# A change to a kernel

A Trainium2 kernel in raw Bass. Each change is traced through the code before it is run; then its result is given, and at the end why.

## The inputs

From the reference program:

~~~python
D_MODEL = 1024
BATCH = 1
SEQ = 512
DEPTH = 2
N_EVEN = (DEPTH + 1) // 2
N_ODD = DEPTH // 2
MLA_HEADS = 8
MLA_Q_RANK = 384
MLA_KV_RANK = 256
MLA_NOPE = 64
MLA_ROPE = 32
MLA_V = 64
MLA_QK = MLA_NOPE + MLA_ROPE
Q_BLOCK = 128
RET_HEADS = 8
RET_DK = 64
RET_DV = 64
RET_CHUNK = 128
RET_DECAY_BASE = 5.0
GLA_HEADS = 4
GLA_DK = 128
GLA_DV = 256
GLA_GATE_RANK = 16
GLA_TAU = 16.0
GLA_CHUNK = 64
D_FF = 2816
CONV_W = 3
ROPE_THETA = 10000.0
EPS = 1e-6
EVEN_SPLIT = (MLA_Q_RANK, MLA_KV_RANK, MLA_ROPE,
              RET_HEADS * RET_DK, RET_HEADS * RET_DK, RET_HEADS * RET_DV, RET_HEADS * RET_DV)
EVEN_IN = MLA_Q_RANK + MLA_KV_RANK + MLA_ROPE + 2 * RET_HEADS * RET_DK + 2 * RET_HEADS * RET_DV
EVEN_OUT = MLA_HEADS * MLA_V + RET_HEADS * RET_DV
ODD_SPLIT = (GLA_HEADS * GLA_DK, GLA_HEADS * GLA_DK, GLA_HEADS * GLA_DV, GLA_HEADS * GLA_DV,
             GLA_GATE_RANK, GLA_GATE_RANK)
ODD_OUT = GLA_HEADS * GLA_DV
D_MIX = D_MODEL
FOX_HEADS = 8
N_GROUPS = 4
def setup_inputs(seed=0):
    out = dict(first_inputs(seed))
    for name, value in second_inputs(seed + 1).items():
        if name != "x":
            out[name + "_2"] = value
    return out
def setup_inputs(seed=0):
    import zlib
    import numpy as np
    out = dict(_drawn_inputs(seed))
    spreads = {}
    factors = {'mla_q_norm': 8.0,
     'mla_kv_norm': 8.0,
     'mla_q_head_norm': 8.0,
     'mla_k_head_norm': 8.0,
     'ret_out_norm': 13.175,
     'gla_b_gate_fwd': 2.996,
     'gla_b_gate_bwd': 3.142,
     'gla_out_norm': 12.255,
     'ffn_conv_b': 2.75,
     's5_a_re_2': 64.0,
     's5_a_im_2': 31.928,
     's5_log_dt_2': 36.304,
     's5_b_re_2': 45.888,
     's5_b_im_2': 49.872,
     's5_c_re_2': 48.296,
     's5_c_im_2': 51.496,
     's5_b_glu_2': 200.0,
     'mlstm_conv_b_2': 48.455,
     'mlstm_i_bias_2': 64.0,
     'moe_b_group_2': 27.109,
     'moe_b_expert_2': 27.149,
     'ffn_norm': 4.205}
    for name, (base, spread) in spreads.items():
        noise = np.random.default_rng([zlib.crc32(name.encode()), seed]).standard_normal(out[name].shape)
        drawn = base * np.exp(spread * noise) if base else spread * noise
        out[name] = jnp.asarray(drawn.astype(out[name].dtype))
    for name, factor in factors.items():
        out[name] = (out[name] * factor).astype(out[name].dtype)
    return out
~~~

## The kernel

This version passes the check below. Parts that the changes do not touch are left out, as marked.

~~~python
from contextlib import ExitStack
import numpy as np
import concourse.bass as bass
from concourse import mybir
ALU = mybir.AluOpType
ACT = mybir.ActivationFunctionType
F32 = mybir.dt.float32
F16 = mybir.dt.float16
U32 = mybir.dt.uint32
I32 = mybir.dt.int32
AX = mybir.AxisListType.X
MUL, ADD, SUB, MAX, MIN = ALU.mult, ALU.add, ALU.subtract, ALU.max, ALU.min
S = 512
# ... lines 14 to 52 left out
WEIGHTS = (
    ("w_in_even", 22, 8), ("w_out_even", 8, 8), ("w_up0", 44, 8), ("w_down0", 8, 22),
    ("w_odd_qk", 9, 8), ("w_odd_v", 16, 8), ("w_out_odd", 8, 8), ("w_up1", 44, 8), ("w_down1", 8, 22),
    ("w_in_even_2", 16, 8), ("w_glu", 4, 4), ("w_out_even_2", 8, 8), ("w_in_odd_2", 32, 8), ("w_out_odd_2", 8, 8),
)
KTS = {name: kt for name, _, kt in WEIGHTS}
PER = {name: min(4, SLOT // (kt * 128)) for name, _, kt in WEIGHTS}
PER["w_odd_qk"] = 3
CHUNKS = [(name, t, min(t + PER[name], nt), kt) for name, nt, kt in WEIGHTS for t in range(0, nt, PER[name])]
FIRST = {}
for _i, _c in enumerate(CHUNKS):
    FIRST.setdefault(_c[0], _i)
def place(name, t):
    return FIRST[name] + t // PER[name], t % PER[name]
class Sig:
    def __init__(self, sem):
        self.sem, self.n, self.at = sem, 0, {}
    def up(self, *event):
        self.n += 1
        self.at[event] = self.n
        return self.sem, 1
# ... lines 74 to 77 left out
    def mark(self, *event):
        self.at[event] = self.n
    def past(self, *event):
        return self.sem, self.at[event]
# ... lines 82 to 84 left out
    def past(self, *event):
        return self.sem, 0
# ... lines 87 to 94 left out
    def wait_ge(self, sem, value):
        if self.seen.get(id(sem), 0) < value:
            self.seen[id(sem)] = value
            self.e.wait_ge(sem, value)
class Parts:
    def __init__(self, hi, lo, inv, sig, tag, inv_at, hi_sig=None):
        self.hi, self.lo, self.inv, self.sig, self.tag, self.inv_at = hi, lo, inv, sig, tag, inv_at
        self.hi_sig = hi_sig
    def ready(self, c):
        return self.sig.past("lo", self.tag, c)
    def hi_ready(self, c):
        return self.hi_sig.past("hi", self.tag, c) if self.hi_sig else self.ready(c)
class Kernel:
# ... lines 108 to 121 left out
        self.PB = [ctx.enter_context(nc.psum_tensor(f"PB{i}", [128, S], F32)) for i in range(8)]
# ... lines 123 to 133 left out
    def s(self, name):
        if name not in self.sigs:
            if name not in self.sems:
                self.sems[name] = self.ctx.enter_context(self.nc.semaphore(name))
            self.sigs[name] = self.kind(self.sems[name])
        return self.sigs[name]
# ... lines 140 to 142 left out
        for name, sig in old.items():
# ... lines 144 to 155 left out
    def quarters(self, i):
        _, t0, t1, kt = CHUNKS[i]
        n, j = (t1 - t0) * kt * 32, i % 2
        raw = [self.raw[:, j, n * q:n * q + n] for q in range(4)]
        hi = [self.WS[:, j, 0, n * q:n * q + n] for q in range(4)]
        lo = [self.WS[:, j, 1, n * q:n * q + n] for q in range(4)]
# ... lines 162 to 165 left out
    def weights(self, i):
        _, t0, t1, kt = CHUNKS[i]
        return [self.WS[:, i % 2, h, 0:(t1 - t0) * kt * 128].rearrange("p (t k c) -> p t k c", t=t1 - t0, k=kt)
                for h in range(2)]
# ... lines 170 to 175 left out
        sig = self.s(f"dve_{stage}")
        return Parts(self.as_hi, self.as_lo, self.sc[:, 41:42], sig, tag, sig.past("inv", tag), self.s(f"act_{stage}"))
def sp_load(k, e, w, i):
    if i >= len(CHUNKS):
        return
    name, t0, t1, kt = CHUNKS[i]
    out = k.raw[:, i % 2, 0:(t1 - t0) * kt * 128].rearrange("p (t n) -> p t n", t=t1 - t0)
    if i >= 2:
        w.wait_ge(*k.s("dve_split").past("lo", i - 2, 3))
# ... lines 185 to 191 left out
def act_squares(k, e, w, i):
    if i < len(CHUNKS):
        for q in range(4):
            act_square(k, e, w, i, q)
def pool_sum(k, e, w, i):
    if i >= len(CHUNKS):
# ... lines 198 to 210 left out
def dve_scale(k, e, w, i):
    if i >= len(CHUNKS):
        return
    _, ar, tot, s, inv, tmp = k.split_cols(i)
    sig = k.s("dve_split")
# ... lines 216 to 219 left out
def act_hi_quarter(k, e, w, i, q):
    _, raw, hi, _ = k.quarters(i)
    _, _, _, s, _, _ = k.split_cols(i)
    w.wait_ge(*k.s("dve_split").past("scale", i))
    if i >= 2:
        w.wait_ge(*k.s("pe_tile").past("chunk", i - 2))
    e.activation(hi[q], raw[q], ACT.Identity, scale=s).then_inc(*k.s("act_split").up("hi", i, q))
def act_hi(k, e, w, i):
    if i < len(CHUNKS):
        for q in range(4):
            act_hi_quarter(k, e, w, i, q)
def dve_lo_quarter(k, e, w, i, q):
    _, raw, hi, lo = k.quarters(i)
    _, _, _, s, _, _ = k.split_cols(i)
    w.wait_ge(*k.s("act_split").past("hi", i, q))
    e.scalar_tensor_tensor(lo[q], raw[q], s, hi[q], MUL, SUB).then_inc(*k.s("dve_split").up("lo", i, q))
def dve_lo(k, e, w, i):
    if i < len(CHUNKS):
        w.wait_ge(*k.s("dve_split").past("scale", i))
        for q in range(4):
            dve_lo_quarter(k, e, w, i, q)
def act_ahead(k, e, w, name, t):
    i, q = place(name, t)
    if q == 0:
        act_squares(k, e, w, i + 1)
    if q == 1 or CHUNKS[i][2] - CHUNKS[i][1] == 1:
        act_hi(k, e, w, i + 1)
def pool_ahead(k, e, w, name, tiles):
    for t in tiles:
        i, q = place(name, t)
        if q == 0:
            pool_sum(k, e, w, i + 1)
def dve_tile_scale(k, e, w, name, t, act):
    i, _ = place(name, t)
    _, _, _, _, inv, _ = k.split_cols(i)
    w.wait_ge(*act.inv_at)
    w.wait_ge(*k.s("dve_split").past("scale", i))
    e.tensor_tensor(k.tile_scale(i), inv, act.inv, MUL).then_inc(*k.s("dve_split").up("sc", i))
def dve_ahead(k, e, w, name, t, act):
    i, q = place(name, t)
    if q == 0:
        dve_tile_scale(k, e, w, name, t, act)
        dve_scale(k, e, w, i + 1)
    if q == 1 or CHUNKS[i][2] - CHUNKS[i][1] == 1:
        dve_lo(k, e, w, i + 1)
def sp_ahead(k, e, w, name, tiles):
    for t in tiles:
        i, q = place(name, t)
        if q == 0:
            sp_load(k, e, w, i + 3)
def pe_tile(k, e, w, name, t, act, bank, first):
    i, q = place(name, t)
    kt = CHUNKS[i][3]
    wh, wl = k.weights(i)
    sig = k.s("pe_tile")
    w.wait_ge(*k.s("dve_split").past("lo", i, q if CHUNKS[i][2] - CHUNKS[i][1] == 4 else 3))
    def low(c):
        if first:
            w.wait_ge(*act.ready(c))
        return e.matmul(bank, wh[:, q, c, :], act.lo[c], start=False, stop=c == kt - 1)
    for c in range(kt):
        if first:
            w.wait_ge(*act.hi_ready(c))
        e.matmul(bank, wh[:, q, c, :], act.hi[c], start=c == 0, stop=False)
        e.matmul(bank, wl[:, q, c, :], act.hi[c], start=False, stop=False)
        if c:
# ... lines 286 to 291 stand in the diff
    wh, wl = k.weights(i)
    sig = k.s("pe_tile")
    out = bank.rearrange("p (a c) -> p a c", a=4)
    c = slice(128 * q, 128 * q + 128)
    w.wait_ge(*k.s("dve_split").past("lo", i, 3))
    for d in range(KT):
        if first:
            w.wait_ge(*act.ready(d))
        e.matmul(out, act.hi[d][:, c], wh[:, :, d, :], start=d == 0, stop=False)
        e.matmul(out, act.hi[d][:, c], wl[:, :, d, :], start=False, stop=False)
        m = e.matmul(out, act.lo[d][:, c], wh[:, :, d, :], start=False, stop=d == KT - 1)
    m.then_inc(*sig.up(name, t0, q))
    if q == 3:
        sig.mark("chunk", i)
def pe_warm(k, e, out, n):
    for _ in range(n):
        e.matmul(out, k.cst("ones"), k.cst("ones"), start=True, stop=True, skip_group_check=True)
def act_evac(k, e, w, name, t, q=None):
    i, _ = place(name, t)
    w.wait_ge(*k.s("pe_tile").past(name, t, *(() if q is None else (q,))))
    w.wait_ge(*k.s("dve_split").past("sc", i))
    return k.tile_scale(i)
def act_rstd(k, e, w, out, src, n, eps, *event, sig):
    e.activation(out, src, ACT.Ln, scale=1.0 / n, bias=eps).then_inc(*sig.up("ln", *event))
    w.wait_ge(*sig.now())
    e.activation(out, out, ACT.Exp, scale=-0.5).then_inc(*sig.up(*event))
def act_root(e, x, n, eps, sig, *event):
    e.activation(x, x, ACT.Sqrt, scale=1.0 / n, bias=eps).then_inc(*sig.up("root", *event))
def act_square_sum(k, e, w, i, a, *event):
    w.wait_ge(*k.s("act_junk").now())
    e.activation(k.junk[:, 0:S], a, ACT.Square, accum_out=k.small[:, 256 + i:257 + i]).then_inc(*k.s("act_junk").up(*event))
def dve_norm(k, e, w, stage, name, tmp):
    v, a = k.s(f"dve_{stage}"), k.s(f"act_{stage}")
    w.wait_ge(*a.past("rstd", "norm"))
    for i in range(KT):
        if i >= 2:
            w.wait_ge(*a.past("hi", "norm", i - 2))
            w.wait_ge(*v.past("lo", "norm", i - 2))
        e.scalar_tensor_tensor(tmp[i % 2], k.x[i], k.col(name, i), tmp[2], MUL, MUL).then_inc(*v.up("h", "norm", i))
        if i >= 1:
            dve_norm_lo(k, e, w, stage, tmp, i - 1)
    dve_norm_lo(k, e, w, stage, tmp, KT - 1)
def dve_norm_lo(k, e, w, stage, tmp, i):
    v, a = k.s(f"dve_{stage}"), k.s(f"act_{stage}")
    which = NORM_GAIN[stage]
# ... lines 337 to 365 left out
        e.activation(hi[i], src, ACT.Identity, scale=k.sc[:, 40:41]).then_inc(*a.up("hi", tag, i))
# ... lines 367 to 371 left out
        e.scalar_tensor_tensor(lo[i], src, k.sc[:, 40:41], hi[i], MUL, SUB).then_inc(*v.up("lo", tag, i))
# ... lines 373 to 378 left out
def pe_out(k, e, w, stage, name, act, then, free, tile=pe_tile, warm=0):
# ... lines 380 to 398 left out
def act_out(k, e, w, stage, name, then):
    v, a = k.s(f"dve_{stage}"), k.s(f"act_{stage}")
    for t in range(8):
# ... lines 402 to 407 left out
        elif then == "sum":
# ... lines 409 to 423 left out
def dve_out(k, e, w, stage, name, act, then):
    v = k.s(f"dve_{stage}")
    for t in range(8):
        i, q = place(name, t)
# ... lines 428 to 442 left out
def setup_sp(k, e, w):
# ... lines 444 to 449 left out
    for q in range(4):
        e.dma_start(k.quarters(0)[1][q], k.ins[CHUNKS[0][0]][q].rearrange("p k c -> p (k c)")).then_inc(*k.s(f"first{q}").dma("w"))
# ... lines 452 to 483 left out
def even0_tiles(k):
    class At:
# ... lines 486 to 504 left out
        low, den = ([[k.small[:, a + 2 * u + i:a + 2 * u + i + 1] for i in range(2)] for u in range(2)] for a in (168, 172))
# ... lines 506 to 521 left out
def even0_pe(k, e, w):
    m, p, a, v, g = even0_tiles(k), k.s("pe_even0"), k.s("act_even0"), k.s("dve_even0"), k.s("pool_even0")
    PB = k.PB
# ... lines 525 to 534 left out
    for t in range(4):
        pe_tile(k, e, w, "w_in_even", t, act, PB[t][:, :], t == 0)
# ... lines 537 to 540 left out
    for t in range(8, 12):
        w.wait_ge(*a.past("rows", t - 8))
        pe_tile(k, e, w, "w_in_even", t, act, PB[t % 4][:, :], False)
# ... lines 544 to 551 left out
    for t in range(12, 22):
        w.wait_ge(*a.past("evac", t - 4))
        pe_tile(k, e, w, "w_in_even", t, act, PB[t % 4][:, :], False)
# ... lines 555 to 603 left out
    def queries(j):
        if j >= 2:
            w.wait_ge(*v.past("qmul", j - 2))
        elif j == 0:
# ... lines 608 to 617 left out
    def turned(what, j):
# ... lines 619 to 622 left out
        elif what == "k":
            w.wait_ge(*a.past("kT", j - 2, 1))
        elif j < 2:
# ... lines 626 to 714 left out
def even0_act(k, e, w):
    m, p, a, v, g = even0_tiles(k), k.s("pe_even0"), k.s("act_even0"), k.s("dve_even0"), k.s("pool_even0")
    PB, H = k.PB, k.h
# ... lines 718 to 789 left out
    for i in range(5):
# ... lines 791 to 800 left out
        if i > 0:
            w.wait_ge(*k.s("pe_tile").past("w_in_even", 21))
# ... lines 803 to 830 left out
    def prob(n, u):
# ... lines 832 to 836 left out
        e.activation(m.prob[u][n % 3], PB[MLA_SCORE[n % 2][u]][:, :], ACT.Exp, scale=-1.0, bias=m.low[u][n % 2],
# ... lines 838 to 908 left out
def even0_dve(k, e, w):
    m, p, a, v, g = even0_tiles(k), k.s("pe_even0"), k.s("act_even0"), k.s("dve_even0"), k.s("pool_even0")
    PB, H = k.PB, k.h
# ... lines 912 to 917 left out
        e.scalar_tensor_tensor(k.as_lo[i], m.h0[i], k.sc[:, 64:65], k.as_hi[i], MUL, SUB).then_inc(*v.up("lo", "norm", i))
# ... lines 919 to 1084 left out
    def top(n, u):
# ... lines 1086 to 1088 left out
        e.tensor_reduce(m.low[u][n % 2], PB[MLA_SCORE[n % 2][u]][:, :], AX, MIN).then_inc(*v.up("top", n, u))
# ... lines 1090 to 1130 left out
def even0_pool(k, e, w):
# ... lines 1132 to 1137 left out
    w.wait_ge(*k.s("pe_tile").past("w_in_even", 21))
# ... lines 1139 to 1147 left out
        stage, before = f"ffn{layer}", ("even0", "odd0")[layer]
        up, down = f"w_up{layer}", f"w_down{layer}"
# ... lines 1150 to 1154 left out
        hi = [k.t(i).bitcast(F16)[:, 0:S] for i in range(FF)]
        lo = [k.t(i).bitcast(F16)[:, S:2 * S] for i in range(FF)]
        then = "sum" if layer else "rms"
    sig = k.s(f"dve_{At.stage}")
# ... lines 1159 to 1319 left out
        e.tensor_tensor(z5.t2, l2i, l1r, MUL).then_inc(*v.up("s5_l3", 1))
        e.tensor_tensor(l3r, l2r, l1r, MUL).then_inc(*v.up("s5_l3", 2))
        e.tensor_tensor(l3i, l2r, l1i, MUL).then_inc(*v.up("s5_l3", 3))
        w.wait_ge(*v.now())
        e.tensor_tensor(l3r, l3r, z5.t1, SUB).then_inc(*v.up("s5_l3", 4))
        e.tensor_tensor(l3i, l3i, z5.t2, ADD).then_inc(*v.up("s5_lam", 3))
        w.wait_ge(*v.now())
        e.tensor_tensor(z5.t1, l2r, l2r, MUL).then_inc(*v.up("s5_l4", 0))
        e.tensor_tensor(z5.t2, l2i, l2i, MUL).then_inc(*v.up("s5_l4", 1))
        e.scalar_tensor_tensor(l4i, l2r, 2.0, l2i, MUL, MUL).then_inc(*v.up("s5_l4", 2))
        w.wait_ge(*v.now())
        e.tensor_tensor(l4r, z5.t1, z5.t2, SUB).then_inc(*v.up("s5_lam", 4))
    if t - 1 in S5_TURNS:
        s = S5_TURNS[t - 1]
        w.wait_ge(*p.past("s5_turn", s, 1))
        e.tensor_copy(z5.driveT[1][s], k.PB[5 + 2 * (s % 2)][:, :]).then_inc(*v.up("s5_turn", s))
    if t == S5_KERN + 1:
        w.wait_ge(*p.past("s5_kern"))
        e.tensor_copy(z5.kern, k.PB[4][:, :]).then_inc(*v.up("s5_kern"))
def s5_pool(k, e, w):
    z5 = s5_at(k)
    w.wait_ge(*k.s("pe_odd0").past("total", 7))
    e.dma_start(z5.br, k.ins["s5_br"]).then_inc(*k.s("in_s5_b").dma("re"))
    e.dma_start(z5.bi, k.ins["s5_bi"]).then_inc(*k.s("in_s5_b").dma("im"))
    e.dma_start(z5.out[0][0], k.ins["s5_cr"]).then_inc(*k.s("in_s5_c").dma("re"))
    e.dma_start(z5.out[1][0], k.ins["s5_ci"]).then_inc(*k.s("in_s5_c").dma("im"))
def ffn_sp(k, e, w, layer):
    m = ffn_at(k, layer)
    sp_ahead(k, e, w, m.up, range(2 * FF))
    sp_ahead(k, e, w, m.down, range(8))
def ffn_pool(k, e, w, layer):
    m = ffn_at(k, layer)
    if layer:
        e.dma_start(k.wf[:, :], k.ins["w_fox_f"]).then_inc(*k.s("in_fox_f").dma("w"))
        s5_pool(k, e, w)
    for g, tiles in enumerate((range(2 * EARLY), range(2 * EARLY, 2 * FF))):
        pool_ahead(k, e, w, m.up, tiles)
        w.wait_ge(*k.s(f"dve_{m.stage}").past("sum", "hid", g))
        e.partition_all_reduce(k.small[:, 289:290], k.small[:, 288:289], 128, bass.bass_isa.ReduceOp.add).then_inc(
            *k.s(f"pool_{m.stage}").up("total", "hid", g))
    pool_ahead(k, e, w, m.down, range(8))
def ffn_pe(k, e, w, layer):
    m = ffn_at(k, layer)
    v = k.s(f"dve_{m.stage}")
    act = k.normed_parts(m.stage, 2 * layer + 1)
# ... lines 1365 to 1371 stand in the diff
        w.wait_ge(*v.past("hid", FF - 1))
        if layer:
            w.wait_ge(*k.s("act_ffn1").past("s5_turn", 0))
    pe_out(k, e, w, m.stage, m.down, m.parts, m.then, free, pe_down, 10)
def pe_down(k, e, w, name, t, act, bank, first):
    i, _ = place(name, t)
    wh, wl = k.weights(i)
    sig, late = k.s("pe_tile"), k.PB[LATE_BANKS[t % 2]][:, :]
    w.wait_ge(*k.s("dve_split").past("lo", i, 3))
    for c in range(FF):
        out = bank if c < EARLY else late
        if first:
            w.wait_ge(*act.hi_ready(c))
        if c == EARLY and t >= 2:
            w.wait_ge(*act.sig.past("out", t - 2))
        if c == EARLY and first:
            pe_warm(k, e, late[:, 0:128], 6)
        e.matmul(out, wh[:, 0, c, :], act.hi[c], start=c in (0, EARLY), stop=False)
        e.matmul(out, wl[:, 0, c, :], act.hi[c], start=False, stop=False)
        if first:
            w.wait_ge(*act.ready(c))
        x = e.matmul(out, wh[:, 0, c, :], act.lo[c], start=False, stop=c in (EARLY - 1, FF - 1))
        if c == EARLY - 1:
            x.then_inc(*sig.up(name, t, "early"))
    x.then_inc(*sig.up(name, t))
    sig.mark("chunk", i)
def ffn_act(k, e, w, layer):
    m = ffn_at(k, layer)
    v, a = k.s(f"dve_{m.stage}"), k.s(f"act_{m.stage}")
    if layer:
        z5 = s5_at(k)
        e.activation(z5.dt, k.col("log_dt", n=16), ACT.Exp).then_inc(*a.up("s5_dt"))
    w.wait_ge(*k.s(f"pe_{m.before}").past("total", 7))
    act_rstd(k, e, w, m.tmp[2], k.PB[3][:, :], D, k.col("eps6"), "rstd", "norm", sig=a)
    act_norm(k, e, w, m.stage, m.tmp)
    if layer:
        w.wait_ge(*v.past("s5_mag"))
        e.activation(z5.mag, z5.mag, ACT.Exp).then_inc(*a.up("s5_mag"))
    def hi(i):
        g = int(i >= EARLY)
        w.wait_ge(*v.past("inv", "hid", g))
        if i >= 3:
            w.wait_ge(*v.past("lo", "hid", i - 3))
        e.activation(m.hi[i], m.hid[i], ACT.Identity, scale=m.s[g]).then_inc(*a.up("hi", "hid", i))
    for t in range(2 * FF):
# ... lines 1417 to 1439 left out
def ffn_dve(k, e, w, layer):
# ... lines 1441 to 1460 left out
        e.scalar_tensor_tensor(m.lo[i], m.hid[i], m.s[int(i >= EARLY)], m.hi[i], MUL, SUB).then_inc(*v.up("lo", "hid", i))
    for t in range(2 * FF):
        i, b = t // 2, k.PB[t % 4]
        c, tap = m.cv[i % 3], m.tap[(t // 4) % 2]
        if t % 4 == 0:
            dve_tile_scale(k, e, w, m.up, t, act)
            src = k.cols[:, COL[f"cw{layer}"][0]:COL[f"cw{layer}"][0] + 3 * FF].rearrange("p (j t) -> p j t", j=3)
            w.wait_ge(*k.s("dve_split").past("sc", place(m.up, t)[0]))
            e.tensor_scalar(tap, src[:, :, i:i + 2], k.tile_scale(place(m.up, t)[0]), None, MUL).then_inc(*v.up("taps", t // 4))
# ... lines 1470 to 1475 left out
            dve_scale(k, e, w, place(m.up, t)[0] + 1)
        if t % 4 == 1:
            dve_lo(k, e, w, place(m.up, t)[0] + 1)
# ... lines 1479 to 1501 left out
def dve_down(k, e, w, m):
    v = k.s(f"dve_{m.stage}")
    for t in range(8):
        dve_ahead(k, e, w, m.down, t, m.parts)
        i, out = place(m.down, t)[0], k.x[t]
# ... lines 1507 to 1510 left out
        w.wait_ge(*k.s("pe_tile").past(m.down, t, "early"))
        w.wait_ge(*k.s("dve_split").past("sc", i))
        e.scalar_tensor_tensor(out, k.PB[OUT_BANKS[t % 4]][:, :], k.tile_scale(i), out, MUL, ADD).then_inc(*v.up("early", t))
        w.wait_ge(*k.s("pe_tile").past(m.down, t))
# ... lines 1515 to 1517 left out
def odd0_at(k):
    class At:
# ... lines 1520 to 1531 left out
        chunk = [k.t(37), k.t(38)]
# ... lines 1533 to 1538 left out
        hi, lo = [x.bitcast(F16)[:, 0:S] for x in gr], [x.bitcast(F16)[:, S:2 * S] for x in gr]
    sig = k.s("dve_odd0")
# ... lines 1541 to 1551 left out
    return k.PB[b[0 if q in (1, 2) else 1]][:, 256 * (q // 2):256 * (q // 2) + 256]
# ... lines 1553 to 1562 left out
              (1, 5): [(3, 7, 1)]}
def gates_at(table, place, gate):
    for h, s, *one in table.get(place, ()):
        for d in one or range(2):
            gate(h, s, d)
def odd0_sp(k, e, w):
    sp_ahead(k, e, w, "w_odd_qk", range(9))
    sp_ahead(k, e, w, "w_odd_v", range(16))
    sp_ahead(k, e, w, "w_out_odd", range(8))
def odd0_pe(k, e, w):
    m, p, a, v, g = odd0_at(k), k.s("pe_odd0"), k.s("act_odd0"), k.s("dve_odd0"), k.s("pool_odd0")
    PB = k.PB
    act = k.normed_parts("odd0", 2)
    def gate(h, s, d):
        z, ab, tb = gate_banks(h, s)
        if s == 0:
            w.wait_ge(*k.s("in_gate").past("w"))
            w.wait_ge(*a.past("qk", 0))
            if h:
                w.wait_ge(*a.past("abs", h - 1, d))
            e.matmul(PB[z[d]][:, :], m.wg[:, d, 128 * h:128 * h + 128], m.ga, start=True, stop=True).then_inc(*p.up("z", h, d))
        if s == 6:
            w.wait_ge(*g.past("k", h, d))
            if d == 1:
                w.wait_ge(*v.past("at", h, 0))
            elif h == 2:
                w.wait_ge(*a.past("r", 12))
            elif h:
                w.wait_ge(*v.past("at", h - 1, 1))
            for q in range(4):
                c = slice(128 * q, 128 * q + 128)
                x = e.matmul(PB[ab][:, c], m.kc[h][d][:, c], m.qc[d][:, c], start=True, stop=True)
            x.then_inc(*p.up("A", h, d))
        if s == 7:
            w.wait_ge(*g.past("kd", h, d))
            if d == 1:
                w.wait_ge(*a.past("kdn", h, 0))
            elif h == 2:
                w.wait_ge(*a.past("r", 13))
            elif h:
                w.wait_ge(*a.past("kdn", h - 1, 1))
            for q in range(4):
                c = slice(128 * q, 128 * q + 128)
                x = e.transpose(PB[tb][:, c], m.bb[h % 2][d][:, c], k.cst("ident"))
            x.then_inc(*p.up("T", h, d))
# ... lines 1608 to 1614 stand in the diff
            w.wait_ge(*(a.past("v", 0, q) if n else a.past("qk", 8 if q == 0 else 4 + q)))
            pe_rows(k, e, w, "w_odd_v", 4 * n, q, act, PB[q][:, :], False)
            gates_at(GATES_V, 4 * n + q, gate)
    for t in range(8, 16):
        w.wait_ge(*(a.past("v", 1, t - 8) if t < 12 else a.past("r", t - 4)))
        pe_tile(k, e, w, "w_odd_v", t, act, PB[t % 4][:, :], False)
        gates_at(GATES_R, t, gate)
    def intra(h):
        w.wait_ge(*v.past("at", h, 1))
        w.wait_ge(*a.past("v", 1, 3))
        if h == 0:
            w.wait_ge(*a.past("r", 15))
            w.wait_ge(*a.past("abs", 3, 0))
        elif h == 1:
            w.wait_ge(*a.past("kdn", 1, 1))
        else:
            w.wait_ge(*v.past("head", h - 2, 1))
        for q in (1, 2, 0, 3):
            x = e.matmul(gla_out(k, h, q), m.at[h % 2][:, 128 * q:128 * q + 128], m.gv[:, q, 256 * h:256 * h + 256], start=q < 2,
                         stop=False, skip_group_check=True)
        x.then_inc(*p.up("intra", h))
    def state(h, n):
        for d in range(2):
            w.wait_ge(*a.past("kdn", h, d))
            if (h, n) == (0, 0):
                w.wait_ge(*(a.past("abs", 3, 1) if d else a.past("r", 14)))
            elif (h, n) == (2, 1):
                w.wait_ge(*v.past("inv", "mix"))
                w.wait_ge(*(a.past("kdn", 3, 1) if d else v.past("at", 3, 1)))
            else:
                w.wait_ge(*v.past("S", *gla_state_past(h, n), d))
        for d in range(2):
            c = n if d == 0 else 7 - n
            r0, q = 64 * (c % 2), c // 2
            e.matmul(PB[gla_state(h, n, d)][:, 0:256], m.kc[h][d][r0:r0 + 64, 128 * q:128 * q + 128],
                     m.gv[r0:r0 + 64, q, 256 * h:256 * h + 256], start=True, stop=True, skip_group_check=True).then_inc(
                *p.up("state", h, n, d))
    def inter(h, n):
        for d in range(2):
            w.wait_ge(*v.past("S", h, n - 1, d))
            w.wait_ge(*g.past("qb", h, d))
        for d in range(2):
            c = n if d == 0 else 7 - n
            r0, q = 64 * (c % 2), c // 2
            e.matmul(gla_out(k, h, q)[r0:r0 + 64, :], m.qb[h][d][:, 64 * c:64 * c + 64], m.sst[d][(n + 1) % 2], start=False,
# ... lines 1660 to 1682 left out
    def free(bank):
        if bank == 4:
            w.wait_ge(*v.past("head", 2, 1))
        elif bank == 5:
# ... lines 1687 to 1689 left out
    def channels(t, bank, first, last):
        i, q = place("w_out_odd", t)
        wh, wl = k.weights(i)
        w.wait_ge(*k.s("dve_split").past("lo", i, 3))
        for c in range(first, last):
            w.wait_ge(*m.parts.ready(c))
            e.matmul(bank, wh[:, q, c, :], m.hi[c], start=c == 0, stop=False)
            e.matmul(bank, wh[:, q, c, :], m.lo[c], start=False, stop=False)
            x = e.matmul(bank, wl[:, q, c, :], m.hi[c], start=False, stop=c == KT - 1)
        if last == KT:
            x.then_inc(*k.s("pe_tile").up("w_out_odd", t))
    def tile(k, e, w, name, t, act, bank, first):
# ... lines 1702 to 1708 left out
        else:
            pe_tile(k, e, w, name, t, act, bank, False)
    pe_out(k, e, w, "odd0", "w_out_odd", m.parts, "rms", free, tile)
def odd0_act(k, e, w):
    m, p, a, v, g = odd0_at(k), k.s("pe_odd0"), k.s("act_odd0"), k.s("dve_odd0"), k.s("pool_odd0")
    PB, H = k.PB, k.h
# ... lines 1715 to 1717 left out
    def gate(h, s, d):
# ... lines 1719 to 1730 left out
        if s == 3:
# ... lines 1732 to 1737 left out
            if h == 2:
                w.wait_ge(*k.s("pe_tile").past("w_odd_v", 15))
# ... lines 1740 to 1750 left out
    for t in range(9):
        act_ahead(k, e, w, "w_odd_qk", t)
        sc = act_evac(k, e, w, "w_odd_qk", t)
# ... lines 1754 to 1813 left out
def odd0_dve(k, e, w):
    m, p, a, v, g = odd0_at(k), k.s("pe_odd0"), k.s("act_odd0"), k.s("dve_odd0"), k.s("pool_odd0")
    PB, H = k.PB, k.h
    act = k.normed_parts("odd0", 2)
    dve_norm(k, e, w, "odd0", "mix_odd", m.tmp)
    def gate(h, s, d):
# ... lines 1820 to 1827 left out
        if s == 2:
            w.wait_ge(*a.past("ln", h, d))
            w.wait_ge(*v.past("min", h, d))
            w.wait_ge(*g.past("chunk"))
            e.tensor_tensor(bb, bb, ax, SUB).then_inc(*v.up("gate", h, d))
            w.wait_ge(*v.now())
            if d == 0:
                e.tensor_tensor_scan(ax, m.chunk[0], bb, 0.0, MUL, ADD).then_inc(*v.up("b", h, d))
            else:
                e.tensor_tensor_scan(ax[:, ::-1], m.chunk[1][:, ::-1], bb[:, ::-1], 0.0, MUL, ADD).then_inc(*v.up("b", h, d))
# ... lines 1838 to 1849 left out
    for t in range(9):
        dve_ahead(k, e, w, "w_odd_qk", t, act)
        if t % 3 == 0:
            i = place("w_odd_qk", t)[0]
            w.wait_ge(*k.s("dve_split").past("sc", i))
# ... lines 1855 to 1873 left out
        e.scalar_tensor_tensor(m.lo[i], H[i], k.sc[:, 40:41], m.hi[i], MUL, SUB).then_inc(*v.up("lo", "mix", i))
    for h in range(4):
        for n in range(8):
            for d in range(2):
# ... lines 1878 to 1882 left out
                if n == 0:
                    if h:
                        w.wait_ge(*p.past("inter", h - 1, 7, d))
                    w.wait_ge(*k.s("pe_tile").past("w_odd_v", 15))
                    e.tensor_copy(new, ps).then_inc(*v.up("S", h, n, d))
                elif n < 7:
# ... lines 1889 to 1892 left out
                    e.scalar_tensor_tensor(new, old, m.dec[h][d][:, c:c + 1], ps, MUL, ADD).then_inc(*v.up("S", h, n, d))
# ... lines 1894 to 1912 left out
def odd0_pool(k, e, w):
# ... lines 1914 to 1916 left out
    pool_ahead(k, e, w, "w_odd_qk", range(1))
    for d in range(2):
        e.memset(m.at[d], 0.0).then_inc(*g.up("cleared"))
        e.memset(m.chunk[d], 1.0).then_inc(*g.up("ones", d))
        edge = 0 if d == 0 else 63
        w.wait_ge(*g.now())
        e.memset(m.chunk[d][:, edge:S:64], 0.0).then_inc(*g.up("chunk"))
    def gate(h, s, d):
# ... lines 1925 to 1932 left out
        if s == 5:
# ... lines 1934 to 1937 left out
            if h == 2:
                w.wait_ge(*k.s("pe_tile").past("w_odd_v", 15))
# ... lines 1940 to 1943 left out
    for t in range(9):
        if t:
            pool_ahead(k, e, w, "w_odd_qk", [t])
# ... lines 1947 to 2043 left out
def even1_at(k):
    class At:
# ... lines 2046 to 2054 left out
        low, den, inv = ([k.small[:, a + 4 * i:a + 4 * i + 4] for i in range(2)] for a in (224, 248, 312))
# ... lines 2056 to 2060 left out
        hi = [k.t(i).bitcast(F16)[:, 0:S] for i in (36, 37, 39)] + k.as_hi[3:]
        lo = [k.t(i).bitcast(F16)[:, S:2 * S] for i in (36, 37, 39)] + k.as_lo[3:]
    sig = k.s("dve_even1")
# ... lines 2064 to 2102 left out
def even1_sp(k, e, w):
# ... lines 2104 to 2108 left out
    for h in range(8):
# ... lines 2110 to 2112 left out
        elif h == 0:
# ... lines 2114 to 2121 left out
    w.wait_ge(*k.s("pe_tile").past("w_glu", 3))
# ... lines 2123 to 2127 left out
def even1_pe(k, e, w):
    m, z5 = even1_at(k), s5_at(k)
    p, a, v, g = k.s("pe_even1"), k.s("act_even1"), k.s("dve_even1"), k.s("pool_even1")
    PB = k.PB
# ... lines 2132 to 2137 left out
    for t in range(4):
        if t == 3:
            w.wait_ge(*v.past("fox_z"))
        pe_tile(k, e, w, "w_in_even_2", t, act, PB[t][:, :], t == 0)
# ... lines 2142 to 2156 left out
    for t in range(4, 12):
        w.wait_ge(*a.past("evac", t - 4))
        pe_tile(k, e, w, "w_in_even_2", t, act, PB[t % 4][:, :], False)
# ... lines 2160 to 2217 left out
    def gate(t):
# ... lines 2219 to 2223 left out
        pe_tile(k, e, w, "w_glu", t, m.glu, PB[GLU_BANKS[t]][:, :], t == 0)
# ... lines 2225 to 2242 left out
    def free(bank):
        if bank in FOX_OUT:
            w.wait_ge(*v.past("divide", 6 + FOX_OUT.index(bank)))
        elif bank in FOX_TURN:
# ... lines 2247 to 2250 left out
    def tile(k, e, w, name, t, act, bank, first):
        i, q = place(name, t)
        wh, wl = k.weights(i)
        w.wait_ge(*k.s("dve_split").past("lo", i, 3))
        for n, c in enumerate(MIX_ORDER):
            if first and n == 4:
                back(3)
            if first:
                w.wait_ge(*act.ready(c))
            e.matmul(bank, wh[:, q, c, :], act.hi[c], start=n == 0, stop=False)
            e.matmul(bank, wh[:, q, c, :], act.lo[c], start=False, stop=False)
            x = e.matmul(bank, wl[:, q, c, :], act.hi[c], start=False, stop=n == KT - 1)
        x.then_inc(*k.s("pe_tile").up(name, t))
        if q == CHUNKS[i][2] - CHUNKS[i][1] - 1:
            k.s("pe_tile").mark("chunk", i)
    pe_out(k, e, w, "even1", "w_out_even_2", m.parts, "mean", free, tile)
    pe_layernorm(k, e, w, 0)
def even1_act(k, e, w):
    m, z5 = even1_at(k), s5_at(k)
    p, a, v, g = k.s("pe_even1"), k.s("act_even1"), k.s("dve_even1"), k.s("pool_even1")
    PB = k.PB
    act_parts(k, e, w, "even1", "x", k.x, k.as_hi)
    w.wait_ge(*k.s("pe_tile").past("w_down1", 7))
# ... lines 2274 to 2315 left out
    out = place("w_out_even_2", 0)[0]
# ... lines 2317 to 2324 left out
    def prob(h, i):
# ... lines 2326 to 2331 left out
        e.activation(m.prob[i][:, 0:n], PB[fox_score_bank(h, i)][:, 0:n], ACT.Exp, scale=-1.0,
                     bias=m.low[h % 2][:, i:i + 1], accum_out=m.den[h % 2][:, i:i + 1]).then_inc(*a.up("prob", h, i))
# ... lines 2334 to 2347 left out
    def hi(c):
        if c < 3:
            w.wait_ge(*p.past("observe", 3))
        elif c == 3:
            w.wait_ge(*k.s("pe_tile").past("w_glu", 3))
# ... lines 2353 to 2355 left out
        e.activation(m.hi[c], m.mix[c], ACT.Identity, scale=m.s[1]).then_inc(*a.up("hi", "mix", c))
# ... lines 2357 to 2394 left out
def even1_dve(k, e, w):
    m, z5 = even1_at(k), s5_at(k)
    p, a, v, g = k.s("pe_even1"), k.s("act_even1"), k.s("dve_even1"), k.s("pool_even1")
    PB = k.PB
# ... lines 2399 to 2454 left out
    i = place("w_in_even_2", 4)[0]
    w.wait_ge(*k.s("dve_split").past("sc", i))
# ... lines 2457 to 2470 left out
    def top(h, i):
# ... lines 2472 to 2475 left out
        e.tensor_reduce(m.low[h % 2][:, i:i + 1], PB[fox_score_bank(h, i)][:, 0:n], AX, MIN).then_inc(*v.up("top", h, i))
# ... lines 2477 to 2499 left out
    def glu_scale():
        w.wait_ge(*g.past("total", "mix"))
        scale_of(e, w, v, m.totals, 18, k.sc[:, 88:90], k.sc[:, 90:92], m.tmp, "inv", "mix")
        i = place("w_glu", 0)[0]
        _, _, _, _, inv, _ = k.split_cols(i)
        w.wait_ge(*k.s("dve_split").past("scale", i))
        w.wait_ge(*v.past("inv", "mix"))
        e.tensor_tensor(k.tile_scale(i), inv, m.glu.inv, MUL).then_inc(*k.s("dve_split").up("sc", i))
    def glu_lo(c):
        w.wait_ge(*a.past("hi", "y", c))
        e.scalar_tensor_tensor(k.as_lo[c], m.ys[c], m.s[0], k.as_hi[c], MUL, SUB).then_inc(*v.up("lo", "y", c))
    def lo(c):
        w.wait_ge(*a.past("hi", "mix", c))
        e.scalar_tensor_tensor(m.lo[c], m.mix[c], m.s[1], m.hi[c], MUL, SUB).then_inc(*v.up("lo", "mix", c))
    for i in range(4):
        top(0, i)
    out = place("w_out_even_2", 0)[0]
# ... lines 2517 to 2547 left out
def even1_pool(k, e, w):
# ... lines 2549 to 2551 left out
    w.wait_ge(*k.s("pe_tile").past("w_down1", 7))
# ... lines 2553 to 2558 left out
    pool_sum(k, e, w, place("w_out_even_2", 0)[0])
# ... lines 2560 to 2571 left out
def moe_slots(k, layer):
    i = place(LAST_OUT[layer], 7)[0]
# ... lines 2574 to 2594 left out
def sp_moe_fourth(k, e, w, layer):
    i = place(LAST_OUT[layer], 7)[0]
    if i + 1 < len(CHUNKS):
        w.wait_ge(*k.s("dve_split").past("lo", i + 1, 3))
    w.wait_ge(*k.s("dve_split").past("lo", i, 3))
    w.wait_ge(*k.s("pe_tile").past("chunk", i))
# ... lines 2601 to 2620 left out
        both = k.T[:, 49, 194:258].rearrange("p (q e) -> p q e", q=4)
# ... lines 2622 to 2627 left out
        before = k.T[:, 46, 384:448].rearrange("p (q e) -> p q e", q=4)
# ... lines 2629 to 2645 left out
def moe_sp(k, e, w, layer):
# ... lines 2647 to 2669 left out
    sp_load(k, e, w, place(LAST_OUT[layer], 7)[0] + 3)
# ... lines 2671 to 2681 left out
def moe_pe(k, e, w, layer):
    m = moe_at(k, layer)
    p, a, v, g = (k.s(f"{n}_{m.stage}") for n in ("pe", "act", "dve", "pool"))
    PB = k.PB
# ... lines 2686 to 2739 left out
    def down_lone():
# ... lines 2741 to 2751 left out
        p.mark("down", b, 0)
        p.mark("down", b, 1)
    def up(b):
        for u in range(2):
            w.wait_ge(*k.s(f"in_up{slot(b, u)}" if experts(b) else f"in_more_up{slot(b, u)}").past(layer, b))
        w.wait_ge(*a.past("turn", b))
        w.wait_ge(*v.past("turn", b))
        if b >= 2:
            w.wait_ge(*v.past("hid", b - 2))
        for c in range(KT):
            for u in range(2):
                r = slice(64 * u, 64 * u + 64)
                x = e.matmul(PB[2 + b % 2][r, :], m.xT[b % 2][:, 128 * c + 64 * u:128 * c + 64 * u + 64],
                             m.gu[slot(b, u)][:, 512 * c:512 * c + 512], start=c == 0, stop=c == KT - 1,
                             skip_group_check=True)
        x.then_inc(*p.up("up", b))
# ... lines 2768 to 2774 left out
    def down(b):
# ... lines 2776 to 2790 left out
        p.mark("down", b)
# ... lines 2792 to 2797 left out
    for b in range(NB):
# ... lines 2799 to 2809 left out
        elif b > 0:
# ... lines 2811 to 2825 left out
def moe_act(k, e, w, layer):
    m = moe_at(k, layer)
    p, a, v, g = (k.s(f"{n}_{m.stage}") for n in ("pe", "act", "dve", "pool"))
    PB = k.PB
# ... lines 2830 to 2867 left out
    for b in range(NB):
# ... lines 2869 to 2873 left out
        elif b > 0:
# ... lines 2875 to 2877 left out
    def weigh(q):
        w.wait_ge(*k.s(f"in_y{2 * q}").past(layer))
        w.wait_ge(*v.past("weights"))
# ... lines 2881 to 2905 left out
def moe_dve(k, e, w, layer):
    m = moe_at(k, layer)
    p, a, v, g = (k.s(f"{n}_{m.stage}") for n in ("pe", "act", "dve", "pool"))
    PB = k.PB
# ... lines 2910 to 2937 left out
    e.tensor_tensor(m.both, pairs[0], pairs[1], ADD).then_inc(*v.up("both"))
    w.wait_ge(*v.now())
    e.tensor_tensor(m.before[:, 1, :], m.both[:, 0, :], m.both[:, 1, :], ADD).then_inc(*v.up("before", 1))
    e.tensor_copy(m.before[:, 0, :], m.both[:, 0, :]).then_inc(*v.up("before", 0))
    w.wait_ge(*v.now())
    e.tensor_tensor(m.before[:, 2, :], m.before[:, 1, :], m.both[:, 2, :], ADD).then_inc(*v.up("before", 2))
    w.wait_ge(*v.now())
    e.tensor_tensor(m.before[:, 3, :], m.before[:, 2, :], m.both[:, 3, :], ADD).then_inc(*v.up("before", 3))
# ... lines 2946 to 2972 left out
    for j, x in enumerate(pairs):
        e.tensor_tensor(x, x, m.at, MUL).then_inc(*v.up("place", j))
# ... lines 2975 to 2989 left out
    def ids(b0, b1):
        w.wait_ge(*p.past("ids", b1))
        e.tensor_scalar(m.x_i[:, b0:b1], PB[7][:, b0:b1], 2048.0, None, ADD).then_inc(*v.up("ids", b0))
        for b in range(b0, b1):
            v.mark("ids", b)
# ... lines 2995 to 3029 left out
    e.tensor_tensor(m.w2, m.w1, m.den, MUL).then_inc(*v.up("weights"))
# ... lines 3031 to 3045 left out
    for b in range(NB):
# ... lines 3047 to 3053 left out
        elif b > 0:
# ... lines 3055 to 3066 left out
        elif b < 5:
# ... lines 3068 to 3133 left out
                                     oob_is_err=False).then_inc(*k.s(f"in_more_down{s}").dma(layer, b + 1))
    w.wait_ge(*v.past("pos_i"))
    w.wait_ge(*p.past("down", NB - 1))
    for j in range(2):
        w.wait_ge(*k.s(f"out_y{j}").past(layer, NB - 1 - (NB - 1 - j) % 2))
    for q in range(4):
        for i in range(2):
            at = bass.IndirectOffsetOnAxis(m.pos_i[:, 4 * i + q:4 * i + q + 1], 0)
            e.indirect_dma_start(m.y[2 * q + i], None, k.out_d[layer], at).then_inc(*k.s(f"in_y{2 * q + i}").dma(layer))
def odd1_at(k):
    class At:
        qk = [k.t(i) for i in range(16)]
        vv = k.T[:, 16:24, :].rearrange("p (q a) b -> p q (a b)", q=4)
        og = [k.t(i) for i in range(24, 32)]
        wg = k.flat(41, 42, 512).rearrange("p (k e) -> p k e", k=8)
        tap = [k.small[:, 32 + 16 * i:48 + 16 * i].rearrange("p (j t) -> p j t", j=4) for i in range(2)]
        ig, z, t1, t2, F, a_, mx, en = (k.t(32 + i, 0, 8) for i in range(8))
        one = k.t(40, 0, 8)
        mask = k.t(41)[:, 0:128]
        mxb = [k.t(42 + h) for h in range(8)]
        ac = k.small[:, 0:32].rearrange("p (j h) -> p j h", j=4)
        dd = [k.wide8[:, i, :] for i in range(3)]
        sel = k.wide[0:20, 3 * S:8 * S]
        st = [k.t(i) for i in (34, 35, 36)]
        acc = [k.t(32), k.t(33)]
        rows = (20, 12)
        den = [k.T[0:r, 40, 128 * i:128 * i + 128] for i, r in enumerate(rows)]
        floor = [k.T[0:r, 40, 256 + 128 * i:384 + 128 * i] for i, r in enumerate(rows)]
    return At
EARLY_HEADS, STEPS = 5, 35
def den_row(h):
    return (0, 4 * h) if h < EARLY_HEADS else (1, 4 * (h - EARLY_HEADS))
def odd1_sp(k, e, w):
    sp_ahead(k, e, w, "w_in_odd_2", range(32))
    w.wait_ge(*k.s("pe_odd1").past("spread", 7))
    w.wait_ge(*k.s("dve_odd1").past("head", 7))
    sp_moe_weights(k, e, w, 1)
    sp_ahead(k, e, w, "w_out_odd_2", range(4))
    sp_moe_fourth(k, e, w, 1)
def odd1_pe(k, e, w):
    m, p, a, v, g = odd1_at(k), k.s("pe_odd1"), k.s("act_odd1"), k.s("dve_odd1"), k.s("pool_odd1")
    PB = k.PB
    act = k.normed_parts("moe0", 5)
    act.tag = "x"
    name = "w_in_odd_2"
# ... lines 3179 to 3185 stand in the diff
                x = e.matmul(PB[4][0:64, :], m.wg[:, c, :], k.x[c], start=c == 0, stop=c == KT - 1)
            x.then_inc(*p.up("gates"))
    for n in range(2):
        for q in range(4):
            w.wait_ge(*(a.past("v", 0, q) if n else v.past("conv", 12 + q, 2)))
            pe_rows(k, e, w, name, 16 + 4 * n, q, act, PB[q][:, :], False)
    for t in range(24, 32):
        w.wait_ge(*(a.past("v", 1, t - 24) if t < 28 else a.past("o", t - 4)))
        pe_tile(k, e, w, name, t, act, PB[t % 4][:, :], False)
    w.wait_ge(*v.past("mx"))
    for j in range(4):
        x = e.transpose(PB[5][:, 8 * j:8 * j + 8], m.a_[:, 128 * j:128 * j + 128], k.cst("ident", 8, 0, 8))
    x.then_inc(*p.up("ac"))
    def score(n):
        h, lo = n // 4, 128 * (n % 4)
        if n >= 3:
            w.wait_ge(*v.past("score", n - 3))
        else:
            w.wait_ge(*a.past("o", 31))
        e.matmul(PB[n % 3][:, lo:S], m.qk[8 + h][:, lo:lo + 128], m.qk[h][:, lo:S], start=True, stop=True).then_inc(
            *p.up("score", n))
    def value(n):
        h, j = n // 4, n % 4
        lo, st, b = 128 * j, m.st[j - 1] if j else m.acc[h % 2], PB[3 + h % 2]
        w.wait_ge(*v.past("score", n))
        if j == 0 and h >= 2:
            w.wait_ge(*v.past("num", h - 2))
        if n == 0:
            w.wait_ge(*v.past("ac"))
            w.wait_ge(*a.past("z"))
        e.matmul(b[:, lo:S], m.vv[:, j, 128 * h:128 * h + 128], st[:, lo:S], start=j == 0, stop=j == 3,
                 skip_group_check=True).then_inc(*p.up("value", n))
    def den(n):
        h, j = n // 4, n % 4
        g, r = den_row(h)
        w.wait_ge(*v.past("acc" if j else "score", n))
        if g:
            w.wait_ge(*a.past("den", 0))
        r += j
        n_rows = m.rows[g]
        e.matmul(PB[5][0:n_rows, 0:128], k.cst("oh20", 128, 19 - r, n_rows), m.acc[h % 2][:, 128 * j:128 * j + 128],
                 start=r == 0, stop=r == n_rows - 1, skip_group_check=True).then_inc(*p.up("den", n))
    def spread(h):
        g, r = den_row(h)
        w.wait_ge(*k.s("in_sel").past("odd1"))
# ... lines 3231 to 3256 left out
def odd1_act(k, e, w):
    m, p, a, v, g = odd1_at(k), k.s("pe_odd1"), k.s("act_odd1"), k.s("dve_odd1"), k.s("pool_odd1")
    PB, name = k.PB, "w_in_odd_2"
# ... lines 3260 to 3290 left out
    w.wait_ge(*k.s("pe_tile").past(name, 31))
# ... lines 3292 to 3297 left out
    for n in range(32):
        h, j, d = n // 4, n % 4, m.dd[n % 3]
        lo, mid = 128 * j, 128 * j + 128
# ... lines 3301 to 3307 left out
        if n == 3:
            w.wait_ge(*p.past("gates"))
            w.wait_ge(*k.s("dve_moe0").past("lo", "x", KT - 1))
# ... lines 3311 to 3322 left out
def odd1_dve(k, e, w):
    m, p, a, v, g = odd1_at(k), k.s("pe_odd1"), k.s("act_odd1"), k.s("dve_odd1"), k.s("pool_odd1")
    PB, name = k.PB, "w_in_odd_2"
    act = k.normed_parts("moe0", 5)
    for t in range(16):
        i = place(name, t)[0]
        if t % 4 == 0:
            dve_tile_scale(k, e, w, name, t, act)
            src = k.cols[:, COL["mcw"][0]:COL["mcw"][0] + 64].rearrange("p (j t) -> p j t", j=4)
            w.wait_ge(*k.s("dve_split").past("sc", i))
# ... lines 3333 to 3366 left out
    w.wait_ge(*k.s("pe_tile").past(name, 31))
# ... lines 3368 to 3371 left out
        lo = 128 * j
# ... lines 3373 to 3378 left out
        lo = 128 * j
# ... lines 3380 to 3390 left out
        lo = 128 * j
# ... lines 3392 to 3431 left out
def odd1_pool(k, e, w):
# ... lines 3433 to 3452 left out
    w.wait_ge(*k.s("pe_tile").past(name, 31))
# ... lines 3454 to 3459 left out
    sig = k.s("out_x")
# ... lines 3461 to 3588 left out
def layout(**a):
# ... lines 3590 to 3656 left out
    out["w_odd_qk"] = np.concatenate([tiles_of(w[:, 3072:]), tiles_of(w[:, :1024])])
# ... lines 3658 to 3664 left out
        up = a["ffn_w_up"][l]
# ... lines 3666 to 3669 left out
        up = np.concatenate([a["moe_w_gate_2"][l], a["moe_w_up_2"][l]], 2).reshape(16, 8, 128, 512)
# ... lines 3671 to 3707 left out
~~~

## The check

Each version is built for the chip and then run in the instruction-level simulator with its race detector on. The run must end, and the outputs must be finite and agree with the reference within bounds. A version can fail by a data race, a semaphore race, a deadlock, NaN or inf, wrong values, a read of memory that it has not written, or a refusal by the build. The simulator fills memory that was never written with NaN and refuses most reads of bytes that still belong to an earlier tile.

## Change 1, to the kernel above

~~~diff
--- before.py
+++ after.py
@@ -286,6 +286,27 @@
             low(c - 1)
     low(kt - 1).then_inc(*sig.up(name, t))
     if q == CHUNKS[i][2] - CHUNKS[i][1] - 1:
+        sig.mark("chunk", i)
+def pe_pair(k, e, w, name, t, act, banks):
+    i, q = place(name, t)
+    kt, n = CHUNKS[i][3], CHUNKS[i][2] - CHUNKS[i][1]
+    wh, wl = k.weights(i)
+    sig = k.s("pe_tile")
+    w.wait_ge(*k.s("dve_split").past("lo", i, q + 1 if n == 4 else 3))
+    def low(c, j):
+        w.wait_ge(*act.ready(c))
+        return e.matmul(banks[j], wh[:, q + j, c, :], act.lo[c], start=False, stop=c == kt - 1)
+    for c in range(kt):
+        w.wait_ge(*act.hi_ready(c))
+        for j in range(2):
+            e.matmul(banks[j], wh[:, q + j, c, :], act.hi[c], start=c == 0, stop=False)
+            e.matmul(banks[j], wl[:, q + j, c, :], act.hi[c], start=False, stop=False)
+        if c:
+            for j in range(2):
+                low(c - 1, j)
+    for j in range(2):
+        low(kt - 1, j).then_inc(*sig.up(name, t + j))
+    if q + 1 == n - 1:
         sig.mark("chunk", i)
 def pe_rows(k, e, w, name, t0, q, act, bank, first):
     i, _ = place(name, t0)
@@ -1365,7 +1386,10 @@
     for t in range(2 * FF):
         if t >= 4:
             w.wait_ge(*v.past("hid" if t % 2 else "conv", t // 2 - 2))
-        pe_tile(k, e, w, m.up, t, act, k.PB[t % 4][:, :], t == 0)
+        if t == 0:
+            pe_pair(k, e, w, m.up, 0, act, [k.PB[j][:, :] for j in range(2)])
+        elif t >= 2:
+            pe_tile(k, e, w, m.up, t, act, k.PB[t % 4][:, :], False)
         if layer:
             s5_pe(k, e, w, t)
     def free(bank):
@@ -1608,7 +1632,10 @@
     for t in range(9):
         if t >= 4:
             w.wait_ge(*a.past("qk", t - 4))
-        pe_tile(k, e, w, "w_odd_qk", t, act, PB[t % 4][:, :], t == 0)
+        if t == 0:
+            pe_pair(k, e, w, "w_odd_qk", 0, act, [PB[j][:, :] for j in range(2)])
+        elif t >= 2:
+            pe_tile(k, e, w, "w_odd_qk", t, act, PB[t % 4][:, :], False)
         gates_at(GATES_QK, t, gate)
     for n in range(2):
         for q in range(4):
@@ -3179,7 +3206,11 @@
     for t in range(16):
         if t >= 4:
             w.wait_ge(*v.past("conv", t - 4, 2))
-        pe_tile(k, e, w, name, t, act, PB[t % 4][:, :], t == 0)
+        if t == 0:
+            w.wait_ge(*k.s("dve_moe0").past("x", 1))
+            pe_pair(k, e, w, name, 0, act, [PB[j][:, :] for j in range(2)])
+        elif t >= 2:
+            pe_tile(k, e, w, name, t, act, PB[t % 4][:, :], False)
         if t == 2:
             w.wait_ge(*k.s("in_mgate").past("w"))
             for c in range(KT):
~~~

### Trace

1. The hunks in order.
 - Hunk 1 adds `pe_pair`, which interleaves tiles `t` and `t+1` of one chunk over two banks. It uses `dve_split`, `pe_tile` and the activation signals. The old `sig.mark("chunk", i)` of `pe_tile` stays, and `pe_pair` ends with its own mark.
 - Hunk 2, `ffn_pe` (both layers): tiles 0 and 1 of `w_up0`/`w_up1` go to PB[0] and PB[1] as a pair; `pe_tile` runs from t = 2 on.
 - Hunk 3, `odd0_pe`: the same for `w_odd_qk`, 9 tiles in chunks of 3.
 - Hunk 4, `odd1_pe`: the same for `w_in_odd_2`, with a new wait on `dve_moe0` `("x", 1)`.

2. Matmul count and flags in `pe_pair`, kt = 8. At c = 0, bank 0 gets `wh*hi` with start=True and `wl*hi` with start=False; then bank 1 gets the same. At c = 1 both banks get `wh*hi[1]` and `wl*hi[1]`, then `low(0, 0)` and `low(0, 1)`. At c = 4 the same occurs with `low(3, j)`. At c = 7 `low(6, j)` follows, and after the loop `low(7, 0)` and `low(7, 1)` carry stop=True, since `stop=c == kt - 1`. Each bank receives 24 matmuls, the three products for each of 8 channels, in the order that `pe_tile` gives it. The sums are unchanged.

3. Do two open groups clear each other? Under the Trainium skill's PSUM page a start matmul clears has_written only in its own 2 KiB bank and the quadrants it writes. `k.PB` holds eight tensors of `[128, S]` F32, 2048 bytes per partition, so PB[0] and PB[1] are separate banks. The start for j = 1 cannot clear the bits of j = 0. Closed by the `psum_tensor(f"PB{i}", [128, S], F32)` line.

4. Weight indices. `wh[:, q + j, c, :]` with q = 0 reads tiles 0 and 1 of a view with t1 - t0 tiles. `place(name, 0)` gives q = 0 in all three places. `w_odd_qk` has PER 3. For the ffn and odd1, the DVE code works at `t % 4 == 0` with `dve_tile_scale`, and the ffn code takes `src[:, :, i:i + 2]` for a chunk, which fits four tiles in a chunk. Index 1 is in range.

5. Weight readiness. With n = 4 the wait is `("lo", i, 1)`. A quarter has n = (t1-t0)*kt*32 = 4*8*32 = 1024 elements, and a tile has 8*128 = 1024, so quarter 1 is exactly tile 1. DVE increments quarter 0 before quarter 1 on one signal, and `past` for quarter 1 covers both. The hi quarter is covered because `dve_lo_quarter` waits `act_split` `("hi", i, q)`. With n = 3 a quarter is 768 elements and tile 1 ends at element 2048, in quarter 2; the wait names quarter 3 and covers it.

6. Could the earlier wait on quarter 1 lock up? Previously PE could run tile 0 with only quarter 0 done. The first chunk of `w_up0` is split inside the preceding stage: `dve_out` runs `dve_lo` for chunk i + 1 at q == 1 of the previous chunk, all four quarters in one loop. That work depends on `act_split` and on `pe_tile` chunk i - 2, not on tile 0 of the new chunk. For `w_in_odd_2`, `sp_moe_fourth` waits `("lo", i + 1, 3)` while the MoE weights are still being loaded, so it too is due long before. No cycle.

7. Activation readiness. In the pair, hi[c] is guarded by `act.hi_ready(c)` and lo[c] by `act.ready(c)` in `low`. These were the waits of `pe_tile` with first=True. Tile 1 formerly had none because tile 0 had passed them all; here each read of lo[c] or hi[c] by j = 1 follows the same wait. The `w` wrapper skips a value already seen, which drops only repeats.

8. Increments. `low(kt - 1, j).then_inc(*sig.up(name, t + j))` raises `pe_tile` for tile 0 and then tile 1. Each final matmul carries its own increment, and the TensorE page states that MATMULs complete in program order. The value for `(name, 0)` is reached only after tile 0's last matmul. Later values for tile 2 on keep their order. The chunk mark: q + 1 == n - 1 is 1 == 3 or 1 == 2, false, and the mark is set by `pe_tile` at q = 3 or 2 as before. No increment is lost, and the following chunk's `("chunk", i - 2)` lookups stay valid.

9. What about code between tile 0 and tile 1? In `ffn_pe`, `s5_pe(k, e, w, t)` still runs for t = 0 and t = 1 but after both tiles. In `odd0_pe`, `gates_at(GATES_QK, t, gate)` does the same. Does anything before tile 1 have to come from that work? Tile 1 needs only weights, hi and lo. hi and lo of the norm had to be finished before tile 0 could complete, so they never depended on `s5_pe(0)`. A gate at s = 0 waits `a.past("qk", 0)`, which needs tile 0 only, already issued. No new cycle. The bodies of `s5_pe` and the tables are left out; the visible s5 reads use PB[4] and PB[5 + 2*(s % 2)], so banks 4, 5 and 7.

10. Bank 1, the real change: its first write moves from after all eight channels to just after `hi_ready(0)`. Who last read it? For ffn and odd0, hi 0 comes after h 0, and `dve_norm` begins with `w.wait_ge(*a.past("rstd", "norm"))`. `ffn_act` runs `act_rstd` only after `pe_{before}` `("total", 7)`. The total is over the squares of the finished x tiles, so each output bank had to be evacuated first. `act_rstd` reads PB[3], first written by t = 3. The pair at bank 1 is therefore behind the previous stage's evacuations. For odd0 the same `dve_norm` chain starts the stage. The `total` bodies are not printed, but tile 0 has relied on the same chain for bank 0.

11. Bank 1 in odd1: here there is no norm. `act.tag = "x"` and hi comes from `act_moe0` `("hi", "x", c)`. hi 0 can be ready with only x[0] finished, while a DVE instruction still reads bank 1 for x[1]. That would be a hazard without further ordering. The diff adds `w.wait_ge(*k.s("dve_moe0").past("x", 1))` before the pair. Does it cover the reader? The final loop of `moe_dve` is left out, so the bank of each x[c] and the exact event name are not visible. Bank 0 was already overwritten after only hi 0, so a layout that puts x[4] in bank 0 would need a further order there; one bank per x tile agrees with both waits. Waits on `dve_moe0` from this stage already exist, such as `("lo", "x", KT - 1)`, so the signal is alive here. DVE does not need anything from this stage's PE work to finish x[1], so the wait can end.

12. Consumers of PB[0] and PB[1]. At t = 4 PE waits `("conv", 0)`, `("qk", 0)` or `("conv", 0, 2)` before reusing bank 0; t = 5 has its own. The loop still executes these at t = 4 and 5, because only the tile call for t = 1 is skipped. The gate matmuls at t == 2 of odd1 go to PB[4] after tile 2, as before.

13. Operands are legal: F16 weights and activations from SBUF, 512 fp32 columns out, one bank. No memory is added.

14. Ranking: nothing certain was found. The riskiest new access is the early start matmul into PB[1] in `odd1_pe` while DVE may be finishing x[1]; `w.wait_ge(*k.s("dve_moe0").past("x", 1))` closes it, with its event in unprinted lines. In the other two stages the rstd chain closes it. The forecast is a pass, with a small remainder on a bank race or a missing event in odd1.

Verdict before the run: it passes the check (chance of passing: 85 in 100).

### Result

The version passed the check. It also gave the right result on a Trainium2 chip.

## Why change 1 passed

A near version failed with a data race:

~~~text
PsumBankConflict: PSUM bank conflict (core 0): PE WRITE(PB1) and the earlier DVE READ(PB1) both use PSUM bank 1, partitions 0-31, and nothing orders them: the earlier instruction is DVE instruction #2029 and engine PE is only synchronized with DVE instructions through #2028.
[cut]
~~~

From that version to this one:

~~~diff
--- before.py
+++ after.py
@@ -3208,4 +3208,5 @@
             w.wait_ge(*v.past("conv", t - 4, 2))
         if t == 0:
+            w.wait_ge(*k.s("dve_moe0").past("x", 1))
             pe_pair(k, e, w, name, 0, act, [PB[j][:, :] for j in range(2)])
         elif t >= 2:
~~~

The place most easily broken is the first write of `PB[1]` in `odd1_pe`. `pe_pair` issues `e.matmul(banks[j], wh[:, q + j, c, :], act.hi[c], start=c == 0, stop=False)` for j = 1 right after `act.hi_ready(0)`. Before the change, tile 1 followed all of tile 0, whose waits ran through `act.ready(7)`; those late waits put DVE's earlier reads of bank 1 before PE's write. In this stage `act.tag = "x"`, so channel 0 can be ready while DVE still reads bank 1.

The line `w.wait_ge(*k.s("dve_moe0").past("x", 1))` closes this. Without it, the near version failed: PE's write and a DVE read both use PSUM bank 1, and PE was synchronized with DVE only through #2028 while the reader was #2029. The read is likely the one that makes x[1]; the message does not name its line, and that part of `moe_dve` is left out.

The rule comes from the message, and the Trainium skill's PSUM page agrees: two engines must not use one bank and quadrant at once. In `ffn_pe` and `odd0_pe`, hi 0 follows the norm's `rstd`, which `ffn_act` takes only after `total` 7 (the matching lines of `odd0_act` are left out), so the previous stage's output reads are likely already behind it.

The trace in hindsight. The forecast was right. Step 11 decided it: it found that hi 0 may precede DVE's last use of bank 1 and named the added wait. The near version's message confirms that hazard, and the pass settles the doubts on the event's existence and on bank 0. Recounted: 24 matmuls per bank, quarters of 1024 and 768 elements, and tile 1 of `w_odd_qk` ending at 2048, inside the third quarter. Step 6 rested partly on an unprinted order of the split work, step 9 on the left-out `s5_pe` and gate tables, step 10 on the unprinted `total` bodies, and step 11 on the left-out end of `moe_dve`.

To carry over. When matmuls of a second output bank are interleaved with the first, check who last read the second bank: the waits of the first tile's later channels may have been its only ordering, and a stage without a norm in front may need its own wait.
